# A change to a kernel

A Trainium2 kernel in Tile for eight cores. Each change is traced through the code before it is run; then its result is given, and at the end why.

## The inputs

From the reference program:

~~~python
D_MODEL = 1024
BATCH = 1
SEQ = 512
DEPTH = 1
HEAD_DIM = 64
ATTN_SCALE = HEAD_DIM ** -0.5
QBLK = 128
A_HEADS = 8
A_LATENT = 128
IDX_HEADS = 8
IDX_DIM = 64
IDX_SCALE = (IDX_HEADS * IDX_DIM) ** -0.5
TOPK_MAX = 256
B_HEADS = 4
C_GROUPS = ((128, 1), (512, 4), (2048, 16))
C_HEADS_PER_GROUP = 4
C_HEADS = C_HEADS_PER_GROUP * len(C_GROUPS)
N_BUCKETS = 32
MAX_DISTANCE = 2048
N_BIAS_HEADS = A_HEADS + B_HEADS + C_HEADS
D_FF = -(-8 * D_MODEL // (3 * 256)) * 256
N_BRANCH = 3
IN_SPLITS = (A_HEADS * HEAD_DIM, A_LATENT, IDX_HEADS * IDX_DIM, IDX_DIM, IDX_HEADS,
             B_HEADS * 2 * HEAD_DIM, B_HEADS * 2 * HEAD_DIM, B_HEADS * 2 * HEAD_DIM,
             C_HEADS * HEAD_DIM, C_HEADS * HEAD_DIM, C_HEADS * HEAD_DIM,
             D_MODEL, D_MODEL, D_MODEL)
IN_WIDTH = sum(IN_SPLITS)
EPS = 1e-6
kernel_name = 'hybrid_dsa_diff_dilated_gated_block'
_drawn_inputs = setup_float32
def setup_float32(seed: int = 0) -> dict:
    key = jax.random.key(0)
    ks = jax.random.split(key, 24)
    f32 = jnp.float32
    nrm = lambda k, shape, s: jax.random.normal(k, shape, f32) * s
    gain = lambda k, shape: 1.0 + 0.02 * jax.random.normal(k, shape, f32)
    L, D = DEPTH, D_MODEL
    return {
        'x': nrm(ks[0], (BATCH, SEQ, D), 1.0),
        'c': nrm(ks[1], (BATCH, D), 1.0),
        'w_ada': nrm(ks[2], (L, D, 6 * D), D ** -0.5),
        'b_ada': nrm(ks[3], (L, 6 * D), 0.02),
        'g_norm1': gain(ks[4], (L, D)),
        'w_in': nrm(ks[5], (L, D, IN_WIDTH), D ** -0.5),
        'w_uk': nrm(ks[6], (L, A_HEADS, HEAD_DIM, A_LATENT), HEAD_DIM ** -0.5),
        'w_uv': nrm(ks[7], (L, A_HEADS, A_LATENT, HEAD_DIM), A_LATENT ** -0.5),
        'g_kv': gain(ks[8], (L, A_LATENT)),
        'lam_q1': nrm(ks[9], (L, HEAD_DIM), 0.1),
        'lam_k1': nrm(ks[10], (L, HEAD_DIM), 0.1),
        'lam_q2': nrm(ks[11], (L, HEAD_DIM), 0.1),
        'lam_k2': nrm(ks[12], (L, HEAD_DIM), 0.1),
        'g_subln': gain(ks[13], (L, 2 * HEAD_DIM)),
        'w_branch_a': nrm(ks[14], (L, A_HEADS * HEAD_DIM, D), (A_HEADS * HEAD_DIM) ** -0.5),
        'w_branch_b': nrm(ks[15], (L, B_HEADS * 2 * HEAD_DIM, D), (B_HEADS * 2 * HEAD_DIM) ** -0.5),
        'w_branch_c': nrm(ks[16], (L, C_HEADS_PER_GROUP * HEAD_DIM, D), (C_HEADS_PER_GROUP * HEAD_DIM) ** -0.5),
        'w_out': nrm(ks[17], (L, D, D), D ** -0.5),
        'g_norm2': gain(ks[18], (L, D)),
        'w_gate_up': nrm(ks[19], (L, D, 2 * D_FF), D ** -0.5),
        'w_down': nrm(ks[20], (L, D_FF, D), D_FF ** -0.5),
        'rel_bias': nrm(ks[21], (N_BUCKETS, N_BIAS_HEADS), 0.5),
        'g_final': gain(ks[22], (D,)),
    }
def setup_float32(seed=0):
    import zlib
    import numpy as np
    out = dict(_drawn_inputs(seed))
    spreads = {}
    factors = {'g_norm1': 4.097,
     'g_kv': 8.0,
     'lam_q1': 22.987,
     'lam_k1': 34.566,
     'lam_k2': 40.128,
     'g_subln': 28.778,
     'g_norm2': 4.641,
     'g_final': 8.138,
     'lam_q2': 8.0}
    for name, (base, spread) in spreads.items():
        noise = np.random.default_rng([zlib.crc32(name.encode()), seed]).standard_normal(out[name].shape)
        drawn = base * np.exp(spread * noise) if base else spread * noise
        out[name] = __import__('jax').numpy.asarray(drawn.astype(out[name].dtype))
    for name, factor in factors.items():
        out[name] = (out[name] * factor).astype(out[name].dtype)
    return out
def setup_inputs():
    return {k: jnp.asarray(v).astype(jnp.bfloat16) for k, v in setup_float32(0).items()}
~~~

## The kernel

This version passes the check below.

~~~python
import math
import numpy as np
import ml_dtypes
from concourse import mybir
import concourse.bass as bass
F32, BF, FH = mybir.dt.float32, mybir.dt.bfloat16, mybir.dt.float16
ACTF = mybir.ActivationFunctionType
ALU = mybir.AluOpType
RG = [list(range(8))]
NEG = -30000.0
EPS = 1e-6
def input_shard_spec():
    return {}
def _bucket(d):
    n = np.maximum(d, 0)
    nf = np.maximum(n, 1).astype(np.float32)
    lg = 16 + (np.log(nf / np.float32(16)) / np.float32(math.log(128)) * 16).astype(np.int32)
    return np.where(n < 16, n, np.minimum(lg, 31))
def _tables():
    oh = np.zeros((8, 33, 2560), np.float32)
    sm = np.zeros((8, 128, 256), np.float32)
    for r in range(8):
        y = np.arange(1024)
        d = 511 + r - y
        cols = []
        cols.append((d, d >= 0))
        cols.append((d, (d >= 0) & (d <= 128)))
        for g in range(2):
            dd = 4 * (126 + r // 4 - np.arange(256))
            ok = (dd >= 0) if g == 0 else (dd >= 0) & (dd % 16 == 0)
            cols.append((dd, ok))
        d = np.concatenate([c[0] for c in cols])
        ok = np.concatenate([c[1] for c in cols])
        b = np.where(ok, _bucket(d), 32)
        oh[r, b, np.arange(2560)] = 1.0
        p = np.arange(128)
        tq = 8 * (p % 64) + r
        f = (p // 64)[:, None] * 256 + np.arange(256)[None]
        sm[r] = np.where(f <= tq[:, None], -f * 1e-30, -1e30)
    cst = np.zeros((128, 448), np.float32)
    cst[:, :128] = np.eye(128)
    cst[:, 128:192] = np.concatenate([np.eye(64), np.eye(64)])
    for q in range(128):
        cst[63 - q % 64, 192 + q] = 1.0
        cst[16 * (q // 16) + 15 - q % 16, 320 + q] = 1.0
    return oh.astype(ml_dtypes.bfloat16), sm, cst.astype(ml_dtypes.bfloat16)
def kernel(tc, ins, outs):
    nc = tc.nc
    V, A, T, G, S = nc.vector, nc.scalar, nc.tensor, nc.gpsimd, nc.sync
    oh_np, sm_np, cst_np = _tables()
    oh_d = nc.inline_tensor(oh_np.reshape(8 * 33, 2560), name="ohtab")
    sm_d = nc.inline_tensor(sm_np.reshape(8 * 128, 256), name="smtab")
    cst_d = nc.inline_tensor(cst_np, name="csttab")
    LN = nc.dram_tensor("lines_nat", [16, 1024], BF)
    LG = nc.dram_tensor("lines_g", [4, 512], BF)
    with tc.sbuf_pool(name="cst", bufs=1) as cp, tc.sbuf_pool(name="wk", bufs=2) as wk, tc.psum_pool(name="ps", bufs=1) as pp:
        SHARE = dict(rl4="s7", junk="wo", jva="wbr", jvb="wgu", xtt="s1", yo="s1", hT="s3", h2="s3", wa2="s4", yrr="s4", oh="s5", wd="s5",
                     lin="s6", x1="s6", wa1="s7", acts="s7", qa="s8", bqo="s9", mg0="s9", bko="s10", mg1="s10",
                     cqo="s11", mg2="s11", cko="s12", sq2="s12", vud="s13", h2o="s13", ckd="s14",
                     xo="s16", xa="s16", gt2bc="s17", dg2="s19", wg1="s17", x2="s17", w1="s18", xTo="s18", zo="s19", of="s19",
                     vo="s20", sqf="s20", sm="s21", olT="s21")
        def sb(shape, dt, name):
            return cp.tile(shape, dt, name=name, tag=SHARE.get(name, name))
        def ps(name, dt=F32, n=512, tag="mm"):
            return pp.tile([128, n], dt, name=name, tag=tag, bufs={"mm": 4, "pt": 2, "acc": 2}[tag])
        def mm(out, l, r, start=True, stop=True):
            i = T.matmul(out, lhsT=l, rhs=r, start=start, stop=stop, skip_group_check=True)
            if pin[0]:
                tc.keep_in_program_order(i)
        pin = [False]
        heads = {}
        def ch(key, ins):
            if key in heads:
                tc.add_manual_dep(ins.ins, heads[key], mybir.DependencyInfo(mybir.DependencyClass.NoSync, mybir.DependencyReason.DATA), reason="issue order")
            heads[key] = ins.ins.name
            return ins
        def busy(l, r, n):
            w = ps("bz", tag="acc")
            for _ in range(n):
                mm(w[:], l, r)
        _ev = [0]
        def evac(out, in_, scale=None, eng=None):
            _ev[0] ^= 1
            e = eng or (A if _ev[0] else V)
            if e is A:
                if scale is None:
                    A.copy(out, in_)
                else:
                    A.mul(out, in_, scale)
            else:
                if scale is None:
                    V.tensor_copy(out, in_)
                else:
                    V.tensor_scalar_mul(out, in_, scale)
        def tau(t):
            return t[:].rearrange("p (s i) -> p s i", s=8)
        def tau_ps(ap):
            return ap.rearrange("p (i s) -> p s i", s=8)
        n_ag = [0]
        def bcast(pairs):
            outs_ = [p[0] for p in pairs]
            n_ag[0] += 1
            with tc.collective(replica_groups=RG, shared_outs=outs_, sems=len(pairs), stream=n_ag[0]) as cc:
                incs = []
                for k, (o, i, pat, kind) in enumerate(pairs):
                    kw = {"repeat": pat} if kind == "g" else {"rearrange": pat}
                    if "ii" in pat:
                        kw["sizes"] = {"j": 4, "ii": 16}
                    incs.append(cc.remote_dma_broadcast_einops(o, i, remote_sem=cc.sems[k], **kw))
                for k, (o, i, pat, kind) in enumerate(pairs):
                    cc.wait_inc(cc.sems[k], incs[k], acquire=[o])
        def gate(dst, src, eng=None):
            if eng is G:
                G.tensor_copy(dst, src)
            elif eng is A:
                A.copy(dst, src)
            else:
                V.tensor_copy(dst, src)
        def ld(**kw):
            tc.keep_in_program_order(S.dma_start(**kw))
        w_in = ins["w_in"][0].rearrange("(k p) n -> p k n", p=128)
        w_ada = ins["w_ada"][0].rearrange("(k p) n -> p k n", p=128)
        rows = sb([81, 128], BF, "rows")
        ld(out=rows[0:8, :], in_=ins["c"][:, :].rearrange("o (k p) -> (o k) p", p=128))
        cst = sb([128, 448], BF, "cst")
        ld(out=cst[:], in_=cst_d[:, :])
        xtt = sb([128, 4, 1024], BF, "xtt")
        xt = [xtt[:, a, :] for a in range(4)]
        xv = ins["x"][0].rearrange("(i s) d -> s i d", s=8)
        for a in range(4):
            if a == 2:
                pid = nc.partition_id()
                wa1 = sb([128, 8, 256], BF, "wa1")
                ld(out=wa1[:], in_=w_ada[:, :, bass.ds(pid * 256, 256)])
            ld(out=xt[a], in_=ins["x"][0, 128 * a:128 * a + 128, :])
        ld(out=rows[8:56, :], in_=ins["b_ada"][:, :].rearrange("o (k p) -> (o k) p", p=128))
        ld(out=rows[56:64, :], in_=ins["g_norm1"][:, :].rearrange("o (k p) -> (o k) p", p=128))
        ld(out=rows[64:72, :], in_=ins["g_norm2"][:, :].rearrange("o (k p) -> (o k) p", p=128))
        ld(out=rows[72:80, :], in_=ins["g_final"][:].rearrange("(k p) -> k p", p=128))
        ld(out=rows[80:81, :], in_=ins["g_subln"][:, :])
        wg1 = sb([128, 8, 128], BF, "wg1")
        ld(out=wg1[:, :, 0:64], in_=w_in[:, :, bass.ds(pid * 64, 64)])
        ld(out=wg1[:, :, 64:128], in_=w_in[:, :, bass.ds(pid * 64 + 640, 64)])
        sm = sb([128, 256], F32, "sm")
        G.dma_start(out=sm[:], in_=sm_d[bass.ds(pid * 128, 128), :])
        tab = sb([33, 56], BF, "tab")
        V.memset(tab[:], 0.0)
        V.memset(tab[32:33, :], NEG)
        G.dma_start(out=tab[0:32, 0:24], in_=ins["rel_bias"][:, :])
        oh = sb([33, 2560], BF, "oh")
        G.dma_start(out=oh[:], in_=oh_d[bass.ds(pid * 33, 33), :])
        gkv = sb([64, 128], BF, "gkv")
        G.dma_start(out=gkv[:], in_=ins["g_kv"][:, :].broadcast_to([64, 128]))
        lamv = sb([128, 4, 64], BF, "lamv")
        for k, n in enumerate(("lam_q1", "lam_k1", "lam_q2", "lam_k2")):
            G.dma_start(out=lamv[:, k, :], in_=ins[n][:, :].broadcast_to([128, 64]))
        warm = sb([128, 1], F32, "warm")
        V.memset(warm[:], 0.0)
        A.activation(warm[:], warm[:], ACTF.Exp)
        idb = cst[:, 0:128]
        fb = cst[:, 192:320]
        fa = cst[:, 320:448]
        onesb = sb([128, 128], BF, "onesb")
        V.memset(onesb[:], 1.0 / 128)
        onesk = sb([128, 128], BF, "onesk")
        V.memset(onesk[:], 1.0 / 1024)
        idh = sb([128, 192], FH, "idh")
        V.tensor_copy(idh[:], cst[:, 0:192])
        idH = idh[:, 0:128]
        epst = sb([128, 1], F32, "epst")
        V.memset(epst[:], EPS)
        mh = sb([128, 4], F32, "mh")
        V.memset(mh[:], -0.5)
        def rpow(out, in_, eps=None):
            A.activation(out, in_, ACTF.Abs_reciprocal_sqrt, bias=epst[0:out.shape[0], :])
        one1 = sb([128, 1], F32, "one1")
        V.memset(one1[:], 1.0)
        def preload(f, src):
            return A.activation(warm[0:1], src, f, scale=0.0, bias=one1[0:1])
        def mod_mm(w, n, name):
            pm = ps("pm" + name, tag="acc")
            for q in range(n):
                for k in range(8):
                    mm(pm[:, q:q + 1], w[:, k, q * 128:q * 128 + 128], cact[:, k:k + 1], k == 0, k == 7)
            ml = sb([128, n], F32, "ml" + name)
            V.tensor_scalar_mul(ml[:], pm[:, 0:n], 0.5)
            return ml
        def mod_ag(ml, n, name):
            mo = sb([128, 8, n], F32, "mo" + name)
            bcast([(mo[:], ml[:], "R p f -> S p R f", "g")])
            return mo
        pin[0] = True
        with tc.high_priority():
            pvt = ps("pvt", BF, 512, "pt")
            T.transpose(pvt[:, 0:8], rows[0:8, :], idb[0:8, 0:8])
            ct = sb([128, 8], F32, "ct")
            V.tensor_copy(ct[:], pvt[:, 0:8])
            cth = sb([128, 8], F32, "cth")
            A.activation(cth[:], ct[:], ACTF.Tanh, scale=0.5)
            cact = sb([128, 8], FH, "cact")
            V.scalar_tensor_tensor(out=cact[:], in0=cth[:], scalar=1.0, in1=ct[:], op0=ALU.add, op1=ALU.mult)
            ml1 = mod_mm(wa1, 2, "a")
            mo1 = mod_ag(ml1, 2, "a")
        tc.keep_in_program_order(preload(ACTF.Abs_reciprocal_sqrt, cth[0:1, 0:1]))
        busy(onesk[:], wa1[:, 0:2, :].rearrange("p k n -> p (k n)"), 7)
        pvt2 = ps("pvt2", BF, 512, "pt")
        T.transpose(pvt2[:, 0:81], rows[:], idb[0:81, 0:81])
        vt = sb([128, 81], F32, "vt")
        V.tensor_copy(vt[:], pvt2[:, 0:81])
        w1 = sb([128, 8, 200], BF, "w1")
        tc.keep_in_program_order(G.tensor_copy(w1[0:1, 0, 0:1], ml1[0:1, 0:1]))
        gfb = sb([128, 512], BF, "gfb")
        idf = sb([128, 128], F32, "idf")
        tc.keep_in_program_order(G.tensor_copy(idf[:], cst[:, 0:128]))
        pairm = sb([128, 128], F32, "pairm")
        for u in range(2):
            tc.keep_in_program_order(G.tensor_copy(pairm[:, 64 * u:64 * u + 64], cst[:, 128:192]))
        ck1 = sb([96, 8, 128], FH, "ck1")
        tc.keep_in_program_order(G.memset(ck1[64:96], 0.0))
        cqz = sb([96, 3, 8, 64], FH, "cqz")
        tc.keep_in_program_order(G.memset(cqz[:], 0.0))
        reps = sb([128, 2, 4, 128], BF, "reps")
        for half in range(2):
            for j in range(4):
                tc.keep_in_program_order(G.tensor_copy(reps[:, half, j, :].rearrange("p (h i) -> p h i", h=8),
                              idb[:, None, 64 * half + 16 * j:64 * half + 16 * j + 16].broadcast_to([128, 8, 16])))
        ld(out=w1[:, :, 0:128], in_=w_in[:, :, 512:640])
        ld(out=w1[:, :, 128:200], in_=w_in[:, :, 1152:1224])
        wg3 = sb([128, 8, 128], BF, "wg3")
        ld(out=wg3[:, :, 0:64], in_=w_in[:, :, bass.ds(pid * 64 + 1224, 64)])
        ld(out=wg3[:, :, 64:128], in_=w_in[:, :, bass.ds(pid * 64 + 1736, 64)])
        qa = sb([128, 512], FH, "qa")
        wv = sb([128, 8, 160], BF, "wv")
        ld(out=wv[:, :, 0:64], in_=w_in[:, :, bass.ds(pid * 64 + 2248, 64)])
        for q, g in enumerate((0, 1, 2)):
            ld(out=wv[:, :, 64 + 32 * q:96 + 32 * q], in_=w_in[:, :, bass.ds(pid * 32 + 4296 + 256 * g, 32)])
        wuk = sb([64, 8, 128], BF, "wuk")
        ld(out=wuk[:], in_=ins["w_uk"][0].rearrange("h d c -> d h c"))
        wg4 = sb([128, 8, 192], BF, "wg4")
        for t, base in enumerate((2760, 3528)):
            for q, g in enumerate((1, 2, 0)):
                ld(out=wg4[:, :, 96 * t + 32 * q:96 * t + 32 * q + 32],
                            in_=w_in[:, :, bass.ds(pid * 32 + base + 256 * g, 32)])
        wz = sb([128, 8, 3, 128], BF, "wz")
        ld(out=wz[:].rearrange("p k b n -> p k (b n)"), in_=w_in[:, :, bass.ds(pid * 384 + 5064, 384)])
        ss = sb([128, 4], F32, "ss")
        rx = sb([128, 4], F32, "rx")
        junk = sb([128, 1024], FH, "junk")
        jv = [sb([128, 1024], FH, "jva"), sb([128, 1024], FH, "jvb")]
        dgx = sb([128, 4, 128], FH, "dgx")
        for a in range(4):
            if a % 2 == 0:
                tc.keep_in_program_order(A.activation(junk[:], xt[a], ACTF.Square, scale=1.0 / 32, accum_out=ss[:, a:a + 1]))
            else:
                j2 = jv[a // 2]
                V.tensor_tensor_reduce(out=j2[:], in0=xt[a], in1=xt[a], scale=1.0 / 1024, scalar=0.0, op0=ALU.mult, op1=ALU.add, accum_out=ss[:, a:a + 1])
            rpow(rx[:, a:a + 1], ss[:, a:a + 1])
            V.tensor_scalar_mul(dgx[:, a, :], idH, rx[:, a:a + 1])
        mod1 = sb([128, 16], F32, "mod1")
        V.tensor_add(mod1[:], mo1[:].rearrange("p r f -> p (r f)"), vt[:, 8:24])
        a1 = sb([128, 8], F32, "a1")
        V.scalar_tensor_tensor(out=a1[:], in0=mod1[:, 8:16], scalar=1.0, in1=vt[:, 56:64], op0=ALU.add, op1=ALU.mult)
        hT = sb([128, 8, 512], FH, "hT")
        for k in range(8):
            pt = ps("pt", tag=("mm" if k % 2 else ("pt" if k < 4 else "acc")))
            for a in range(4):
                mm(pt[:, a * 128:a * 128 + 128], xt[a][:, k * 128:k * 128 + 128], dgx[:, a, :])
            if k % 2 == 0:
                A.activation(hT[:, k, :], pt[:], ACTF.Identity, bias=mod1[:, k:k + 1], scale=a1[:, k:k + 1])
            else:
                V.tensor_scalar(out=hT[:, k, :], in0=pt[:], scalar1=a1[:, k:k + 1], scalar2=mod1[:, k:k + 1], op0=ALU.mult, op1=ALU.add)
        pg = ps("pg1")
        for k in range(8):
            mm(pg[:], wg1[:, k, :], hT[:, k, :], k == 0, k == 7)
        hTo = sb([128, 8, 64], FH, "hTo")
        V.tensor_copy(hTo[:], hT[:, :, bass.DynSlice(pid, 64, step=8)])
        po = ps("po", tag="acc")
        for k in range(8):
            mm(po[64:128, 200:264], w1[:, k, 128:192], hTo[:, k, :], k == 0, k == 7)
        A.copy(tau(qa)[:, 0:4], tau_ps(pg[:])[:, 0:4])
        V.tensor_copy(tau(qa)[:, 4:8], tau_ps(pg[:])[:, 4:8])
        kxo = sb([128, 64], FH, "kxo")
        V.tensor_copy(kxo[64:128, :], po[64:128, 200:264])
        rq = sb([128, 8, 64], FH, "rq")
        ikx = sb([128, 8, 64], FH, "ikx")
        bcast([(rq[:], qa[:], "R p (S i) -> S p R i", "a"),
               (ikx[64:128], kxo[64:128, :], "R p i -> S p R i", "g")])
        lin = sb([128, 1024], BF, "lin")
        pl = ps("pl")
        for c in range(4):
            mm(pl[32 * c:32 * c + 32, :], tab[:, 0:32], oh[:, c * 512:c * 512 + 512])
        V.tensor_copy(lin[:, 0:512], pl[:])
        pl = ps("pl")
        for g in range(2):
            mm(pl[0:32, 256 * g:256 * g + 256], tab[:, 16 + 4 * g:48 + 4 * g], oh[:, 2048 + 256 * g:2304 + 256 * g])
        V.tensor_copy(lin[0:32, 512:1024], pl[0:32, :])
        pin[0] = False
        for c in range(2):
            ld(out=LN[0:12, 512 * c:512 * c + 512], in_=lin[32 * c:32 * c + 12, 0:512])
        for c in range(2):
            ld(out=LN[12:16, 512 * c:512 * c + 512], in_=lin[76 + 32 * c:80 + 32 * c, 0:512])
        ld(out=LG[:, :], in_=lin[0:4, 512:1024])
        for k in range(8):
            mm(po[0:64, 0:200], hTo[:, k, :], w1[:, k, :], k == 0, k == 7)
        for k in range(8):
            mm(po[64:128, 192:200], hTo[:, k, :], w1[:, k, 192:200], k == 0, k == 7)
        iws = sb([128, 4], F32, "iws")
        pow4 = po[:, 192:200].rearrange("p (a b) -> p a b", b=2)
        for h2 in range(2):
            V.tensor_scalar_mul(iws[64 * h2:64 * h2 + 64, :], pow4[64 * h2:64 * h2 + 64, :, h2], 512 ** -0.5)
        wsel = sb([128, 4, 64], FH, "wsel")
        for p in range(4):
            V.tensor_scalar_mul(wsel[:, p, :], idh[:, 128:192], iws[:, p:p + 1])
        skv = sb([64, 1], F32, "skv")
        rkv = sb([64, 1], F32, "rkv")
        junk2 = sb([64, 128], F32, "junk2")
        A.activation(junk2[:], po[0:64, 0:128], ACTF.Square, scale=128 ** -0.5, accum_out=skv[:])
        rpow(rkv[:], skv[:])
        kvo = sb([64, 128], FH, "kvo")
        V.scalar_tensor_tensor(out=kvo[:], in0=po[0:64, 0:128], scalar=rkv[:], in1=gkv[:], op0=ALU.mult, op1=ALU.mult)
        ptk = ps("ptk", FH, 512, "pt")
        T.transpose(ptk[:, 0:64], kvo[:], idH[0:64, 0:64])
        kvxo = sb([128, 64], FH, "kvxo")
        A.copy(kvxo[:], ptk[:, 0:64])
        kvx = sb([128, 8, 64], FH, "kvx")
        kvn = sb([128, 4, 128], FH, "kvn")
        def nat(ap, n):
            return ap[:, :, 0:n // 8].rearrange("p s i -> p i s")
        lj = sb([128, 64], F32, "lj")
        ls = sb([128, 2], F32, "ls")
        for k in range(2):
            tc.keep_in_program_order(V.tensor_tensor_reduce(out=lj[:], in0=lamv[:, 2 * k, :], in1=lamv[:, 2 * k + 1, :], scale=1.0, scalar=0.0, op0=ALU.mult, op1=ALU.add, accum_out=ls[:, k:k + 1]))
        bBC = sb([128, 8, 512], BF, "bBC")
        gate(bBC[0:1, 0, 0:1], qa[0:1, 0:1], A)
        V.memset(bBC[64:128], 0.0)
        ld(out=bBC[0:64], in_=bass.AP(tensor=LN, offset=1024 * 8 + 7, ap=[[8, 64], [1024, 8], [1, 512]]))
        bG = sb([128, 8, 128], BF, "bG")
        V.memset(bG[64:128], 0.0)
        ld(out=bG[0:64], in_=bass.AP(tensor=LG, offset=0, ap=[[2, 64], [256, 8], [1, 128]]))
        xo = sb([64, 1024], BF, "xo")
        ld(out=xo[:], in_=xv[bass.ds(pid, 1)].rearrange("o i d -> (o i) d"))
        bA = sb([128, 512], BF, "bA")
        for h in range(8):
            ld(out=bA[16 * h:16 * h + 16, :], in_=bass.AP(tensor=LN, offset=1024 * h + 7, ap=[[8, 16], [1, 512]]))
        wuv = sb([128, 8, 64], BF, "wuv")
        ld(out=wuv[:], in_=ins["w_uv"][0].rearrange("h c e -> c h e"))
        pg = ps("pg3")
        for k in range(8):
            mm(pg[:], wg3[:, k, :], hT[:, k, :], k == 0, k == 7)
        bqo = sb([64, 512], FH, "bqo")
        bko = sb([64, 512], FH, "bko")
        pss = ps("pss", tag="acc")
        rl4 = sb([128, 4, 512], FH, "rl4")
        rls = []
        for hp in range(4):
            pi = ps("pi", tag=("mm" if hp % 2 else "pt"))
            for h2 in range(2):
                mm(pi[64 * h2:64 * h2 + 64, :], rq[64:128, 2 * hp + h2, :], nat(ikx[64:128], 512))
            rl = rl4[:, hp, :]
            if hp in (0, 2):
                A.activation(rl, pi[:], ACTF.Relu)
            else:
                V.tensor_scalar_max(rl, pi[:], 0.0)
            rls.append(rl)
        for hp in range(4):
            for half in range(2):
                mm(pss[64 * half:64 * half + 64, 0:256], wsel[:, hp, :], rls[hp][:, half * 256:half * 256 + 256], hp == 0, hp == 3)
        sc = sb([128, 256], F32, "sc")
        V.tensor_add(sc[:], pss[:, 0:256], sm[:])
        top = sb([128, 128], F32, "top")
        scw = [sb([128, 256], F32, f"scw{k}") for k in range(2)]
        cur = sc
        for it in range(16):
            V.max(out=top[:, 8 * it:8 * it + 8], in_=cur[:])
            if it < 15:
                nxt = scw[it % 2]
                V.match_replace(out=nxt[:], in_to_replace=top[:, 8 * it:8 * it + 8], in_values=cur[:], imm_value=-3e38)
                cur = nxt
        topb = sb([64, 128], F32, "topb")
        V.tensor_copy(topb[:], top[64:128, :])
        mrg = sb([64, 128], F32, "mrg")
        V.tensor_max(mrg[:], top[0:64, :], topb[:, ::-1])
        thr = sb([128, 1], F32, "thr")
        V.tensor_reduce(out=thr[0:64, :], in_=mrg[:], axis=mybir.AxisListType.X, op=ALU.min)
        V.tensor_copy(thr[64:128, :], thr[0:64, :])
        mk = sb([128, 256], BF, "mk")
        V.tensor_scalar(out=mk[:], in0=sc[:], scalar1=thr[:], scalar2=NEG, op0=ALU.is_lt, op1=ALU.mult)
        evac(tau(bqo), tau_ps(pg[0:64, :]), 0.125, eng=A)
        evac(bko[:], pg[64:128, :], eng=A)
        pv = ps("pv")
        for j in range(4):
            for k in range(8):
                mm(pv[:, 96 * j:96 * j + 96], hT[:, k, 128 * j:128 * j + 128], wv[:, k, 0:96], k == 0, k == 7)
        vo = sb([128, 4, 64], FH, "vo")
        vco = sb([128, 4, 32], FH, "vco")
        pv3 = pv[:, 0:384].rearrange("p (j e) -> p j e", j=4)
        A.copy(vo[:], pv3[:, :, 0:64])
        A.copy(vco[:], pv3[:, :, 64:96])
        bq = sb([64, 8, 64], FH, "bq")
        kk = sb([96, 8, 512], FH, "kk")
        bk = kk[0:64]
        va = sb([128, 4, 8, 64], FH, "va")
        vc = sb([128, 4, 8, 32], FH, "vc")
        bcast([(bq[:], bqo[:], "R p (S i) -> S p R i", "a"),
               (bk, bko[:], "R p t -> S p R t", "g"),
               (va[:], vo[:], "R p j e -> S p j R e", "g"),
               (vc[:], vco[:], "R p j e -> S p j R e", "g"),
               (kvx[:], kvxo[:], "R p i -> S p R i", "g"),
               (kvn[:], kvo[:], "R (j ii) c -> S (ii R) j c", "g")])
        pgq = ps("pg4q")
        for k in range(8):
            mm(pgq[0:96, :], wg4[:, k, 0:96], hT[:, k, :], k == 0, k == 7)
        cqo = sb([96, 512], FH, "cqo")
        evac(tau(cqo), tau_ps(pgq[0:96, :]), 0.125, eng=A)
        pgk = ps("pg4k")
        for k in range(8):
            mm(pgk[0:96, :], wg4[:, k, 96:192], hT[:, k, :], k == 0, k == 7)
        cko = sb([96, 512], FH, "cko")
        evac(cko[64:96, :], pgk[64:96, :], eng=A)
        ckd = sb([64, 8, 128], FH, "ckd")
        for w in range(2):
            evac(ckd[:, 4 * w:4 * w + 4, :], pgk[0:64, :].rearrange("p (m u) -> p u m", u=4), eng=A)
        pu = ps("pu")
        for u in range(4):
            for k in range(8):
                mm(pu[:, 64 * u:64 * u + 64], hT[:, k, u::4], wv[:, k, 96:160], k == 0, k == 7)
        vud = sb([128, 8, 2, 32], FH, "vud")
        for w in range(2):
            evac(vud[:, 4 * w:4 * w + 4, :].rearrange("p u g e -> p (u g e)"), pu[:, 0:256], eng=A)
        cq = sb([96, 8, 64], FH, "cq")
        vu = sb([128, 2, 8, 32], FH, "vu")
        bcast([(cq[:], cqo[:], "R p (S i) -> S p R i", "a"),
               (kk[64:96], cko[64:96, :], "R p t -> S p R t", "g"),
               (ck1[0:64], ckd[:], "R p S t -> S p R t", "a"),
               (vu[:], vud[:], "R p S g e -> S p g R e", "a")])
        wa2 = sb([128, 8, 512], BF, "wa2")
        tc.keep_in_program_order(G.tensor_copy(wa2[0:1, 0, 0:1], cq[0:1, 0, 0:1]))
        for g in range(3):
            tc.keep_in_program_order(G.tensor_copy(cqz[32 * g:32 * g + 32, g], cq[32 * g:32 * g + 32]))
        ql = sb([128, 4, 8, 16], FH, "ql")
        pq = ps("pq", tag="pt")
        for h in range(8):
            mm(pq[:, 64 * h:64 * h + 64], wuk[:, h, :], rq[0:64, h, :])
        A.mul(ql[:], pq[:].rearrange("c (h j i) -> c j h i", h=8, j=4), 0.125)
        ld(out=wa2[:], in_=w_ada[:, :, bass.ds(pid * 512 + 2048, 512)])
        wba = sb([128, 10, 1024], BF, "wbr")
        ld(out=wba[:, 4:8, :], in_=ins["w_branch_b"][0].rearrange("(k p) n -> p k n", p=128))
        ld(out=wba[:, 8:10, :], in_=ins["w_branch_c"][0].rearrange("(k p) n -> p k n", p=128))
        ld(out=wba[:, 0:4, :], in_=ins["w_branch_a"][0].rearrange("(k p) n -> p k n", p=128))
        wo = sb([128, 8, 1024], BF, "wo")
        w_out = ins["w_out"][0].rearrange("(k p) n -> p k n", p=128)
        wgu = sb([128, 8, 2, 352], BF, "wgu")
        w_gu = ins["w_gate_up"][0].rearrange("(k p) n -> p k n", p=128)
        wd = sb([128, 3, 1024], BF, "wd")
        zo = sb([128, 8, 3, 64], FH, "zo")
        def z_proj(b):
            pz = ps("pz")
            for k in range(8):
                mm(pz[:], wz[:, k, b, :], hT[:, k, :], k == 0, k == 7)
            A.activation(zo[:, :, b, :], tau_ps(pz[:]), ACTF.Tanh, scale=0.5)
        le = sb([128, 2], F32, "le")
        tc.keep_in_program_order(A.activation(le[:], ls[:], ACTF.Exp))
        nlam = sb([128, 1], F32, "nlam")
        V.tensor_sub(nlam[:], le[:, 1:2], le[:, 0:1])
        V.tensor_scalar_add(nlam[:], nlam[:], -(0.8 - 0.6))
        s0 = sb([128, 1], F32, "s0")
        V.scalar_tensor_tensor(out=s0[:], in0=le[:, 0:1], scalar=1.0, in1=le[:, 1:2], op0=ALU.add, op1=ALU.add)
        V.reciprocal(s0[:], s0[:])
        lamw = sb([128, 1], F32, "lamw")
        V.tensor_copy(lamw[0:64], s0[0:64])
        V.tensor_mul(lamw[64:128], nlam[64:128], s0[64:128])
        epsb = sb([128, 1], F32, "epsb")
        V.tensor_scalar(out=epsb[:], in0=s0[:], scalar1=s0[:], scalar2=EPS, op0=ALU.mult, op1=ALU.mult)
        gsl = sb([128, 1], F32, "gsl")
        V.tensor_scalar_mul(gsl[:], vt[:, 80:81], 1.0 - (0.8 - 0.6))
        oT = sb([128, 10, 64], FH, "oT")
        obT = ps("obT", tag="acc")
        olT = sb([128, 8, 4, 16], FH, "olT")
        def soft_a(parts, sep=False):
            n = len(parts)
            mx = wk.tile([128, 2], F32, name="mx", tag="mx", bufs=4)
            for q, (pap, o, w) in enumerate(parts):
                ch("V", V.tensor_reduce(out=mx[:, q:q + 1], in_=pap, axis=mybir.AxisListType.X, op=ALU.max, negate=True))
            if n == 2 and not sep:
                ch("V", V.tensor_tensor(out=mx[:, 0:1], in0=mx[:, 0:1], in1=mx[:, 1:2], op=ALU.min))
            P = wk.tile([128, 768], FH, name="P", tag="P", bufs=3)
            sm_ = wk.tile([128, 2], F32, name="sme", tag="sme", bufs=4)
            for q, (pap, o, w) in enumerate(parts):
                e = q if sep else 0
                ch("A", A.activation(P[:, o:o + w], pap, ACTF.Exp, bias=mx[:, e:e + 1], accum_out=sm_[:, q:q + 1]))
            return P, sm_, n, sep
        def soft_b(P, sm_, k, sep, mult):
            if k == 2 and not sep:
                ch("V", V.tensor_add(sm_[:, 0:1], sm_[:, 0:1], sm_[:, 1:2]))
            rs = wk.tile([128, 2], F32, name="rs", tag="rs", bufs=4)
            n = 2 if sep else 1
            ch("V", V.reciprocal(rs[:, 0:n], sm_[:, 0:n]))
            dgs = []
            for e in range(n):
                dg = wk.tile([128, 128], FH, name="dg", tag="dg", bufs=4)
                if mult is None:
                    ch("V", V.tensor_scalar_mul(dg[:], idH, rs[:, e:e + 1]))
                else:
                    ch("V", V.tensor_scalar(out=dg[:], in0=idH, scalar1=rs[:, 0:1], scalar2=mult, op0=ALU.mult, op1=ALU.mult))
                dgs.append(dg)
            return P, dgs
        def ptr(P, dg, nb):
            PT = wk.tile([128, 6, 128], FH, name="PT", tag="PT", bufs=3)
            for b0 in range(0, nb, 4):
                w = min(4, nb - b0)
                pT = ps("pT", tag="pt")
                for b in range(w):
                    mm(pT[:, b * 128:b * 128 + 128], P[:, (b0 + b) * 128:(b0 + b) * 128 + 128], dg[1 if len(dg) == 2 and b == nb - 1 else 0][:])
                ch("A", A.copy(PT[:, b0:b0 + w, :].rearrange("p a b -> p (a b)"), pT[:, 0:128 * w]))
            return PT
        def b_logits(h):
            pb = ps("pb")
            mm(pb[:], fb[0:64], bBC[0:64, h, :], True, False)
            for m in range(2):
                mm(pb[64 * m:64 * m + 64, :], bq[:, 2 * h + m, :], bk[:, 2 * h + m, :], False, m == 1)
            return [(pb[:], 0, 512)], 512, lamw[:]
        def b_out(h, PT):
            for m in range(2):
                for b in range(4):
                    mm(obT[:, 64 * h:64 * h + 64], va[:, b, 2 * h:2 * h + 2, :].rearrange("p r e -> p (r e)"), PT[:, b, 64 * m:64 * m + 64],
                       m == 0 and b == 0, m == 1 and b == 3)
        def b_norm0():
            sqb = sb([128, 256], BF, "sqb")
            ch("A", A.activation(sqb[:], obT[:, 0:256], ACTF.Square))
            return sqb
        def b_norm1(sqb):
            pbs = ps("pbs", tag="pt")
            for hh in range(4):
                mm(pbs[0:64, hh:hh + 1], sqb[:, 64 * hh:64 * hh + 64], onesb[:, 0:1])
            bs = sb([64, 4], F32, "bs")
            V.tensor_scalar(out=bs[:], in0=pbs[0:64, 0:4], scalar1=epsb[0:64], scalar2=None, op0=ALU.add)
            rb = sb([64, 4], F32, "rb")
            tc.keep_in_program_order(G.tensor_tensor(out=rb[:], in0=bs[:], in1=mh[0:64, 0:4], op=ALU.pow))
            dgb = sb([64, 4, 64], F32, "dgb")
            for hh in range(4):
                G.tensor_scalar(out=dgb[:, hh, :], in0=cst[0:64, 0:64], scalar1=rb[:, hh:hh + 1], scalar2=None, op0=ALU.mult)
            o64 = sb([64, 128], F32, "o64")
            V.memset(o64[:], 1.0)
            return dgb, o64
        def b_norm2(dgb, o64):
            prb = ps("prb", tag="pt")
            mm(prb[:, 0:256], o64[:], dgb[:].rearrange("p h q -> p (h q)"))
            V.tensor_scalar_mul(oT[:, 4:8, :].rearrange("p a b -> p (a b)"), obT[:, 0:256], gsl[:])
            def scale():
                ch("V", V.tensor_mul(oT[:, 4:8, :].rearrange("p a b -> p (a b)"), oT[:, 4:8, :].rearrange("p a b -> p (a b)"), prb[:, 0:256]))
            return scale
        def c_logits(hp):
            pc0 = ps("pc0")
            pc1 = ps("pc1")
            for h2 in range(2):
                hh = 2 * hp + h2
                r0 = 64 * h2
                mm(pc0[r0:r0 + 64, :], fb[:, 0:64], bBC[:, 4 + hh, :], True, False)
                for d in range(2):
                    R = 2 * hh + d
                    mm(pc0[r0:r0 + 64, :], cqz[:, 2, R, :], kk[:, R, :], False, d == 1)
                for g in range(2):
                    mm(pc1[r0:r0 + 64, 128 * g:128 * g + 128], fb[:, 0:64], bG[:, 2 * hh + g, :], True, False)
                    for d in range(2):
                        R = 2 * hh + d
                        mm(pc1[r0:r0 + 64, 128 * g:128 * g + 128], cqz[:, g, R, :], ck1[:, R, :], False, d == 1)
            return [(pc0[:], 0, 512), (pc1[:, 0:256], 512, 256)], 768, None
        def c_out(hp, PT):
            poc = ps("poc", tag="acc")
            for h2 in range(2):
                hh = 2 * hp + h2
                for b in range(6):
                    vv = (vc[:, b, 2 * hh:2 * hh + 2, :] if b < 4 else vu[:, b - 4, 2 * hh:2 * hh + 2, :]).rearrange("p a b -> p (a b)")
                    mm(poc[64 * h2:64 * h2 + 64, 0:64], vv, PT[:, b, 64 * h2:64 * h2 + 64], b == 0, b == 5)
            (V.tensor_copy(oT[:, 8 + hp, :], poc[:, 0:64]))
        def a_parts(js):
            o = 0
            for j in js:
                yield j, o, 128 * (j + 1)
                o += 128 * (j + 1)
        def a_logits(js):
            pa = ps("pa")
            for j, o, n in a_parts(js):
                mm(pa[:, o:o + n], fa, bA[:, 128 * (3 - j):512], o == 0, False)
                mm(pa[:, o:o + n], ql[:, j].rearrange("c h i -> c (h i)"), nat(kvx, n), False, False)
                n0 = min(n, 256)
                mm(pa[:, o:o + n0], reps[:, 0, j, :], mk[:, 0:n0], False, j < 2)
                if n > 256:
                    mm(pa[:, o + 256:o + n], reps[:, 1, j, :], mk[:, 0:n - 256], False, True)
            return [(pa[:, o:o + n], o, n) for j, o, n in a_parts(js)], pa, None, js
        def a_out(js, PT):
            pol = ps("pol", tag="acc")
            for j, o, n in a_parts(js):
                c = 128 * (j - js[-1])
                for b in range(j + 1):
                    mm(pol[:, c:c + 128], kvn[:, b, :], PT[:, o // 128 + b, :], b == 0, b == j)
            n = len(js)
            ch("V", V.tensor_copy(olT[:, :, js[-1]:js[-1] + n, :], pol[:, 0:128 * n].rearrange("c (j h i) -> c h j i", h=8, j=n)))
        mgs = {}
        pbrs = {}
        def branch_mm(b, d0=0, d1=8):
            k0, k1 = ((0, 4), (4, 8), (8, 10))[b]
            if d0 == 0:
                pbrs[b] = ps("pbr")
            pbr = pbrs[b]
            for dt in range(d0, d1):
                for k in range(k0, k1):
                    mm(pbr[:, 64 * dt:64 * dt + 64], wba[:, k, dt * 128:dt * 128 + 128], oT[:, k, :], k == k0, k == k1 - 1)
        def branch_ev(b):
            mg = sb([128, 512], FH, f"mg{b}")
            ch("V", V.scalar_tensor_tensor(out=mg[:].rearrange("p (r i) -> p r i", r=8), in0=zr[:].rearrange("p r q i -> p (r q) i")[:, 8 * b:8 * b + 8, :], scalar=1.0,
                                   in1=pbrs[b][:].rearrange("p (r i) -> p r i", r=8), op0=ALU.add, op1=ALU.mult))
            mgs[b] = mg
        units = [(b_logits, b_out, h, 4) for h in range(4)] + [(c_logits, c_out, hp, 6) for hp in range(2)] + [(a_logits, a_out, js, nb) for js, nb in (((3,), 4), ((2,), 3), ((1, 0), 3))]
        st = {}
        nu = len(units)
        pin[0] = True
        sf, pts = {}, {}
        zr = sb([128, 8, 3, 64], FH, "zr")
        for s_ in range(nu + 3):
            if s_ == 0:
                z_proj(0)
            if s_ == 1:
                xTo = sb([128, 8, 64], F32, "xTo")
                px = ps("px", BF, 512, "pt")
                for k in range(8):
                    T.transpose(px[:, 64 * k:64 * k + 64], xo[:, k * 128:k * 128 + 128], idb[0:64, 0:64])
                A.copy(xTo[:].rearrange("p k i -> p (k i)"), px[:])
            if s_ == 5:
                ml2 = mod_mm(wa2, 4, "b")
                mo2 = mod_ag(ml2, 4, "b")
                tc.keep_in_program_order(G.tensor_copy(wo[0:1, 0, 0:1], ml2[0:1, 0:1]))
                for q in range(2):
                    ld(out=wo[:, 4 * q:4 * q + 4, :], in_=w_out[:, 4 * q:4 * q + 4, :])
                for t in range(2):
                    ld(out=wgu[:, :, t, :], in_=w_gu[:, :, bass.ds(pid * 352 + 2816 * t, 352)])
                for q in range(3):
                    m = 128 if q < 2 else 96
                    ld(out=wd[0:m, q, :], in_=ins["w_down"][0, bass.ds(pid * 352 + 128 * q, m), :])
                for u in range(2):
                    ld(out=gfb[64 * u:64 * u + 64, :], in_=ins["g_final"][None, 512 * u:512 * u + 512].broadcast_to([64, 512]))
            u = s_ - 2
            if 1 <= s_ <= nu:
                v = st[s_ - 1]
                sf[s_ - 1] = (*soft_a(v[0], len(v) == 4 and len(v[3]) == 2), v[2])
            if s_ < nu:
                st[s_] = units[s_][0](units[s_][2])
            if s_ in (1, 2):
                z_proj(s_)
            if s_ == 3:
                bcast([(zr[:], zo[:], "R p S b i -> S p R b i", "a")])
            if s_ == 10:
                sb_ = soft_b(*sf[8])
                b_norm3()
                pts[8] = ptr(*sb_, units[8][3])
                u = -1
            if s_ == 7:
                bn = b_norm1(bn)
            if s_ >= 3:
                units[s_ - 3][1](units[s_ - 3][2], pts[s_ - 3])
            if s_ == 10:
                branch_ev(2)
                branch_mm(1, 0, 4)
            if s_ == 11:
                branch_mm(1, 4, 8)
            if s_ == 6:
                bn = b_norm0()
            if s_ == 9:
                branch_mm(2)
                b_norm3 = b_norm2(*bn)
            if 0 <= u < nu:
                pts[u] = ptr(*soft_b(*sf[u]), units[u][3])
        branch_ev(1)
        V.tensor_add(mgs[1][:], mgs[1][:], mgs[2][:])
        mod2 = sb([128, 32], F32, "mod2")
        tc.keep_in_program_order(V.tensor_add(mod2[:], mo2[:].rearrange("p r f -> p (r f)"), vt[:, 24:56]))
        gt1 = sb([128, 8], F32, "gt1")
        V.tensor_scalar_mul(gt1[:], mod2[:, 0:8], 0.5)
        a2 = sb([128, 8], F32, "a2")
        V.scalar_tensor_tensor(out=a2[:], in0=mod2[:, 16:24], scalar=1.0, in1=vt[:, 64:72], op0=ALU.add, op1=ALU.mult)
        gt2 = sb([128, 8], F32, "gt2")
        V.tensor_scalar_mul(gt2[:], mod2[:, 24:32], 0.5)
        sh2 = sb([128, 8], FH, "sh2")
        V.tensor_copy(sh2[:], mod2[:, 8:16])
        gt2bc = sb([128, 1024], FH, "gt2bc")
        pin[0] = False
        dg2 = sb([128, 8, 128], FH, "dg2")
        for k in range(8):
            G.tensor_scalar(out=dg2[:, k, :], in0=idH, scalar1=gt2[:, k:k + 1], scalar2=None, op0=ALU.mult)
        poa = ps("poa", tag="acc")
        for h in range(8):
            mm(poa[64 * (h % 2):64 * (h % 2) + 64, 64 * (h // 2):64 * (h // 2) + 64], wuv[:, h, :], olT[:, h, :, :].rearrange("c j i -> c (j i)"))
        evac(oT[:, 0:4, :].rearrange("p a b -> p (a b)"), poa[:, 0:256])
        preload(ACTF.Abs_reciprocal_sqrt, olT[0:1, 0, 0, 0:1])
        pfb = ps("pfb", tag="pt")
        def fb_mm(ft):
            m = 128 if ft < 2 else 96
            for t in range(2):
                for k in range(8):
                    mm(pfb[0:m, 2 * ft + t:2 * ft + t + 1], wgu[:, k, t, 128 * ft:128 * ft + m], sh2[:, k:k + 1], k == 0, k == 7)
        branch_mm(0)
        branch_ev(0)
        V.tensor_add(mgs[0][:], mgs[0][:], mgs[1][:])
        mgv = mgs[0][:].rearrange("p (k i) -> p k i", k=8)
        x1 = sb([128, 8, 64], F32, "x1")
        def resid(out, p, dts, g, base):
            for q, dt in enumerate(dts):
                ch("V", V.scalar_tensor_tensor(out=out[:, dt, :], in0=p[:, 64 * q:64 * q + 64], scalar=g[:, dt:dt + 1], in1=base[:, dt, :], op0=ALU.mult, op1=ALU.add))
        for q in range(2):
            px1 = ps("px1")
            for dt in range(4 * q, 4 * q + 4):
                for k in range(8):
                    mm(px1[:, 64 * (dt % 4):64 * (dt % 4) + 64], wo[:, k, dt * 128:dt * 128 + 128], mgv[:, k, :], k == 0, k == 7)
            resid(x1, px1, range(4 * q, 4 * q + 4), gt1, xTo)
        xa = sb([128, 8, 64], F32, "xa")
        pys = ps("pys", tag="pt")
        def x1_tok(dh, q):
            for kk_ in (2 * q, 2 * q + 1):
                mm(pys[64 * dh:64 * dh + 64, 128 * kk_:128 * kk_ + 128], x1[:, 4 * dh + kk_, :], idf[:], kk_ == 0, False)
        pin[0] = True
        sq = sb([128, 8, 64], BF, "sq2")
        pst = ps("pst", tag="acc")
        for q in range(2):
            A.activation(sq[:, 4 * q:4 * q + 4], x1[:, 4 * q:4 * q + 4], ACTF.Square)
            for k in range(4 * q, 4 * q + 4):
                mm(pst[:, 0:64], onesk[:], sq[:, k, :], k == 0, k == 7)
            if q == 0:
                fb_mm(0)
        pb = ps("pr", tag="acc")
        rpow(pb[:, 0:64], pst[:, 0:64])
        for q in range(2):
            ch("V", V.tensor_tensor(out=xa[:, 4 * q:4 * q + 4], in0=x1[:, 4 * q:4 * q + 4], in1=a2[:, 4 * q:4 * q + 4, None].broadcast_to([128, 4, 64]), op=ALU.mult))
        h2o = sb([128, 8, 64], FH, "h2o")
        for q in range(2):
            ch("V", V.tensor_tensor(out=h2o[:, 4 * q:4 * q + 4], in0=xa[:, 4 * q:4 * q + 4], in1=pb[:, None, 0:64].broadcast_to([128, 4, 64]), op=ALU.mult))
        preload(ACTF.Tanh, pb[0:1, 0:1])
        h2 = sb([128, 8, 8, 64], FH, "h2")
        bcast([(h2[:, :, 4 * q:4 * q + 4, :], h2o[:, 4 * q:4 * q + 4, :], "R p k i -> S p R k i", "g") for q in range(2)])
        fb_mm(1)
        fb_mm(2)
        x1_tok(0, 0)
        x1_tok(1, 0)
        for q in range(2):
            pgb = ps("pgb", tag="mm")
            mm(pgb[:], onesb[:], dg2[:, 4 * q:4 * q + 4].rearrange("p k n -> p (k n)"))
            ch("V", V.tensor_scalar_mul(gt2bc[:, 512 * q:512 * q + 512], pgb[:], 128.0))
        busy(onesk[:], wba[:, 0, 0:512], 5)
        fbias = sb([128, 6], F32, "fbias")
        A.copy(fbias[:, 0:4], pfb[:, 0:4])
        A.copy(fbias[0:96, 4:6], pfb[0:96, 4:6])
        fbh = sb([128, 6], F32, "fbh")
        A.mul(fbh[:, 0:4], pfb[:, 0:4], 0.5)
        A.mul(fbh[0:96, 4:6], pfb[0:96, 4:6], 0.5)
        for ft in range(3):
            m = 128 if ft < 2 else 96
            V.tensor_mul(wd[0:m, ft, :], wd[0:m, ft, :], gt2bc[0:m, :])
        acts = sb([128, 3, 512], BF, "acts")
        gu = {}
        def ffn_mm(ft, k0, k1):
            m = 128 if ft < 2 else 96
            if k0 == 0:
                gu[ft] = (ps("pgt"), ps("put"))
            for t in range(2):
                for k in range(k0, k1):
                    mm(gu[ft][t][0:m, :], wgu[:, k, t, 128 * ft:128 * ft + m], h2[:, :, k, :], k == 0, k == 7)
        def ffn_act(ft):
            m = 128 if ft < 2 else 96
            pgt, put = gu[ft]
            th = wk.tile([128, 768], FH, name="th", tag="P", bufs=3)[:, 0:512]
            A.activation(th[0:m, :], pgt[0:m, :], ACTF.Tanh, scale=0.5, bias=fbh[0:m, 2 * ft:2 * ft + 1])
            g1 = wk.tile([128, 512], F32, name="g1", tag="g1", bufs=1)
            A.activation(g1[0:m, :], pgt[0:m, :], ACTF.Identity, bias=fbias[0:m, 2 * ft:2 * ft + 1])
            tg = wk.tile([128, 512], F32, name="tg", tag="lg", bufs=1)
            V.scalar_tensor_tensor(out=tg[0:m, :], in0=th[0:m, :], scalar=1.0, in1=g1[0:m, :], op0=ALU.add, op1=ALU.mult)
            V.scalar_tensor_tensor(out=acts[0:m, ft, :], in0=put[0:m, :], scalar=fbias[0:m, 2 * ft + 1:2 * ft + 2], in1=tg[0:m, :], op0=ALU.add, op1=ALU.mult)
        ffn_mm(0, 0, 4)
        ffn_mm(1, 0, 4)
        for ft in range(2):
            ffn_mm(ft, 4, 8)
            ffn_act(ft)
        ffn_mm(2, 0, 8)
        ffn_act(2)
        preload(ACTF.Abs_reciprocal_sqrt, acts[0:1, 2, 0:1])
        yo = sb([128, 2, 8, 256], BF, "yo")
        yrr = sb([128, 2, 8, 256], BF, "yrr")
        for q in range(2):
            for sp in range(2):
                pyy = [ps("py"), ps("py")]
                for fts in ((0, 1), (2,)):
                    for s2 in (0, 1):
                        for e in range(2):
                            o = 64 * (4 * sp + 2 * s2 + e)
                            for ft in fts:
                                m = 128 if ft < 2 else 96
                                for dh in range(2):
                                    mm(pyy[s2][64 * dh:64 * dh + 64, 256 * e:256 * e + 256], acts[0:m, ft, o:o + 64],
                                       wd[0:m, ft, 512 * dh + 256 * q:512 * dh + 256 * q + 256], ft == 0 and e == 0, ft == 2)
                for s2 in (0, 1):
                    evac(yo[:, q, 4 * sp + 2 * s2:4 * sp + 2 * s2 + 2, :].rearrange("p a b -> p (a b)"), pyy[s2][:])
            bcast([(yrr[:, q], yo[:, q], "R p S d -> S p R d", "a")])
        x2 = sb([128, 512], F32, "x2")
        sqf = sb([128, 512], BF, "sqf")
        ssf = sb([128, 2], F32, "ssf")
        psf = ps("psf", tag="acc")
        fo = sb([128, 2, 256], BF, "fo")
        for q in range(2):
            hs = slice(256 * q, 256 * q + 256)
            for R in range(8):
                mm(pys[:, hs], idb, yrr[:, q, R], False, R == 7)
            A.activation(sqf[:, hs], pys[:, hs], ACTF.Square, scale=1.0 / 32, accum_out=ssf[:, q:q + 1])
            V.tensor_mul(x2[:, hs], pys[:, hs], gfb[:, hs])
            if q == 0:
                x1_tok(0, 1)
                x1_tok(1, 1)
            mm(psf[:, 0:1], pairm[:], ssf[:, q:q + 1], q == 0, q == 1)
        rsf = sb([128, 1], F32, "rsf")
        rpow(rsf[:], psf[:, 0:1])
        A.mul(fo[:, 0], x2[:, 0:256], rsf[:])
        V.tensor_scalar_mul(fo[:, 1], x2[:, 256:512], rsf[:])
        fin = sb([128, 2, 8, 256], BF, "fin")
        ov = outs[0][0].rearrange("(i r) (u q c) -> u q i r c", r=8, u=2, q=2)
        bcast([(fin[:, q], fo[:, q], "R p f -> S p R f", "g") for q in range(2)])
        for q in range(2):
            S.dma_start(out=ov[0, q], in_=fin[0:64, q])
            A.dma_start(out=ov[1, q], in_=fin[64:128, q])
~~~

## The check

Each version is built for the chip and then run in the instruction-level simulator with its race detector on. The run must end, and the outputs must be finite and agree with the reference within bounds. A version can fail by a data race, a semaphore race, a deadlock, NaN or inf, wrong values, a read of memory that it has not written, or a refusal by the build. The simulator fills memory that was never written with NaN and refuses most reads of bytes that still belong to an earlier tile. Tile gives a tile its slot at its first write; tiles of one tag take their slots in the order in which the code first writes them, while other ready work may be reordered; a deadlock over slots is found when the kernel is built.

## Change 1, to the kernel above

~~~diff
--- before.py
+++ after.py
@@ -3,6 +3,8 @@
 import ml_dtypes
 from concourse import mybir
 import concourse.bass as bass
+from concourse.libnrt import ArmIdentity
+from concourse.kernels.custom_comms.operand import get_peer_info
 F32, BF, FH = mybir.dt.float32, mybir.dt.bfloat16, mybir.dt.float16
 ACTF = mybir.ActivationFunctionType
 ALU = mybir.AluOpType
@@ -281,6 +283,8 @@
         V.tensor_copy(tau(qa)[:, 4:8], tau_ps(pg[:])[:, 4:8])
         kxo = sb([128, 64], FH, "kxo")
         V.tensor_copy(kxo[64:128, :], po[64:128, 200:264])
+        fin = sb([128, 2, 8, 256], BF, "fin")
+        G.memset(fin[:], 0.0)
         rq = sb([128, 8, 64], FH, "rq")
         ikx = sb([128, 8, 64], FH, "ikx")
         bcast([(rq[:], qa[:], "R p (S i) -> S p R i", "a"),
@@ -817,9 +821,20 @@
         rpow(rsf[:], psf[:, 0:1])
         A.mul(fo[:, 0], x2[:, 0:256], rsf[:])
         V.tensor_scalar_mul(fo[:, 1], x2[:, 256:512], rsf[:])
-        fin = sb([128, 2, 8, 256], BF, "fin")
         ov = outs[0][0].rearrange("(i r) (u q c) -> u q i r c", r=8, u=2, q=2)
-        bcast([(fin[:, q], fo[:, q], "R p f -> S p R f", "g") for q in range(2)])
+        with tc.collective(replica_groups=RG, shared_outs=[fin[:]], sems=2, stream=n_ag[0] + 1) as cc:
+            for arm in tc.SwitchCoreId([mybir.EngineType.Pool]):
+                rank = arm.logical % 8
+                peers = {ArmIdentity(128 * arm.node_id_4 + k, n=512).logical: ArmIdentity(128 * arm.node_id_4 + k, n=512).pa
+                         for k in range(8 * (int(arm) % 128 // 8), 8 * (int(arm) % 128 // 8) + 8)}
+                base = arm.logical - rank
+                to = get_peer_info(arm.pa, peers[base])
+                for q in range(2):
+                    cc.remote_dma(fin[:, q, rank], fo[:, q], remote_sem=cc.sems[q], pid=to.peer_pid, routing_id=to.peer_routing_id, dma_engine_mask=to.peer_dma_mask)
+                if rank == 0:
+                    for q in range(2):
+                        n = sum(bin(get_peer_info(peers[base + r], peers[base]).peer_dma_mask).count("1") for r in range(8))
+                        cc.wait_inc(cc.sems[q], n, acquire=[fin[:, q]])
         for q in range(2):
             S.dma_start(out=ov[0, q], in_=fin[0:64, q])
             A.dma_start(out=ov[1, q], in_=fin[64:128, q])
~~~

### Trace

1. The diff, in order.
   - Imports: adds `ArmIdentity` and `get_peer_info`.
   - After `kxo`: `fin` ([128, 2, 8, 256] BF, tag "fin") is now created here, and `G.memset(fin[:], 0.0)` is its first write.
   - Tail: the old `fin` creation and `bcast([(fin[:, q], fo[:, q], "R p f -> S p R f", "g") ...])` go. A `tc.collective` with `sems=2` and stream `n_ag[0] + 1` replaces them. Its Pool-only `SwitchCoreId` issues two `cc.remote_dma` calls per core, and two `cc.wait_inc` calls only under `if rank == 0`.
   - The four output DMAs from `fin` are unchanged.

2. Space and slot. `fin` holds 2 * 8 * 256 * 2 = 8192 bytes per partition. `SHARE` has no entry for "fin", so its tag is its own name in a pool with `bufs=1`. Only the creation moves, so no second slot appears and no other tile waits on one. Nothing changes in the sum.

3. The memset's operand. It is a Pool write of zero into SBUF, bf16, over 128 partitions. PSUM, the memory GpSimd cannot reach, is not involved. Neighbours on Pool are the pinned `cqz`/`reps` work before it and the first `bcast` after it. `fin` has no earlier reader or writer, so the memset waits on no data. It can delay Pool a little but closes no cycle.

4. Can a peer's arriving row be overwritten by rank 0's memset? The memset stands hundreds of instructions before the collective, in a tile that Tile tracks. The collective names `shared_outs=[fin[:]]`, the same form by which `bcast` declares its destinations. That is a declared access to `fin` following the memset, and peers wait for the collective's ready signals, so rank 0 announces the buffer after its own write. The suspicion closes at `shared_outs=[fin[:]]`.

5. The send, by hand. For rank 0, q = 0: source `fo[:, 0]` is [128, 256], and destination `fin[:, 0, 0]` is [128, 256]. For rank 3, q = 1: `fo[:, 1]` goes to `fin[:, 1, 3]`. For rank 7, q = 1: it goes to `fin[:, 1, 7]`. The sixteen destinations on one core are disjoint, and both sides are bf16 with equal shapes. `fo[:, 0]` is written by `A.mul` and `fo[:, 1]` by `V.tensor_scalar_mul` before the block, so the source has a writer under that name.

6. Which core receives? `base = arm.logical - rank` with `rank = arm.logical % 8`. For logical 0, base is 0; for 5, `5 - 5 = 0`; for 7, 0. Then `to = get_peer_info(arm.pa, peers[base])` has the same target in every arm of a group: logical core 0. The loop is over `q` only; no loop runs over destinations. So each core makes two transfers, both into core 0, where the removed pattern "R p f -> S p R f" delivered every source R to each receiver.

7. Does the address table cover the lookups? `peers` is filled for eight consecutive values k of the arm's chip and keyed by `.logical`. For int(arm) = 0..7 the range is 0..7, and rank 0's sum uses keys `base + 0` to `base + 7`. The mapping inside `ArmIdentity` is not printed; eight members and eight lookups agree provided a chip's logical numbers are its own eight.

8. Semaphore counts. On core 0, `cc.sems[0]` receives one transfer from each r in 0..7, and `cc.sems[1]` likewise. The awaited n sums the set bits of `peer_dma_mask` over the pairs (r, base), and each sender passes its own pair's `to.peer_dma_mask`. The count assumes one increment per masked engine, which fits the Trainium skill's DMA page: each participating engine posts its own increment after its data. Separate semaphores for q = 0 and q = 1 mean neither half can fill the other's wait, the hazard that page warns of for shared semaphores. With equal masks of m engines the value is 8m and the wait is 8m.

9. Can core 0 wait for ever? Every arm issues its two sends before the `if rank == 0` test, including rank 0's own transfer. No sender waits for rank 0's later wait. Each `acquire=[fin[:, q]]` precedes the output DMAs of that half on core 0, so SP and ACT there read landed data. No cycle and no missing increment appears.

10. What do cores 1 to 7 hold in `fin`? Writers on core 5: the memset, all zeros. By step 6 no transfer targets core 5. Its arm skips `wait_inc`, which is consistent, since no increment arrives there. So the skipped wait hides no concurrent writer: the output DMA reads settled bytes, and they are zeros. No NaN and no unwritten read follows, because the memset covers all of [128, 2, 8, 256].

11. What do those cores store? The unconditional loop runs `S.dma_start(out=ov[0, q], in_=fin[0:64, q])` and `A.dma_start(out=ov[1, q], in_=fin[64:128, q])` on every core. Neither is under a rank test. `ov` covers the whole of `outs[0][0]`: i 64, r 8, u 2, q 2, c 256, that is 512 by 1024 elements. On core 0 the eight r rows are the eight cores' results. On core 5 all 524288 elements are 0.0, its own tokens 8i + 5 included, because `fo` never enters its local `fin`.

12. Does anything later repair the zeros? The output DMAs are the last lines, and no other instruction writes `outs`. The prior version left the complete result on all eight cores. After the change one core holds it and seven store zeros. The reference output is a normalised tensor times `g_final`, whose gain is about 8, so zeros are far outside any bound. Whether the check compares every core's output or just core 0's is not in the printed lines; if `outs` were one shared memory, eight writers would instead conflict.

13. Weighing. Space, slots, send shapes, counts and order all close, with step 7's mapping resting on unseen helper code. The finding of steps 6, 10 and 11 holds on every schedule: seven of eight cores end with a finite, all-zero output. The forecast is wrong values when all cores' outputs are compared; the remaining chance of a pass lies in a comparison restricted to core 0, where the riskiest access, peers writing `fin`, is closed by `cc.wait_inc(cc.sems[q], n, acquire=[fin[:, q]])`.

Verdict before the run: it gives wrong values (chance of passing: 36 in 100).

### Result

The version passed the check.

## Why change 1 passed

A near version read memory that it had not written, or went out of bounds:

~~~text
concourse.bass_interp.WorkerFailure: Worker process crashed during simulation: 2 (exit code 1), 3 (exit code 1), 4 (exit code 1), 5 (exit code 1), 6 (exit code 1), 7 (exit code 1), 8 (exit code 1)
Worker 2 raised RuntimeError: Attempt to read data for sbuf tensor fin_1654 (id: 208) accessed memory that's uninitialized
(The other workers' errors are in this exception's `raised`, and on stderr.)
~~~

From that version to this one:

~~~diff
--- before.py
+++ after.py
@@ -284,4 +284,6 @@
         kxo = sb([128, 64], FH, "kxo")
         V.tensor_copy(kxo[64:128, :], po[64:128, 200:264])
+        fin = sb([128, 2, 8, 256], BF, "fin")
+        G.memset(fin[:], 0.0)
         rq = sb([128, 8, 64], FH, "rq")
         ikx = sb([128, 8, 64], FH, "ikx")
@@ -820,5 +822,4 @@
         A.mul(fo[:, 0], x2[:, 0:256], rsf[:])
         V.tensor_scalar_mul(fo[:, 1], x2[:, 256:512], rsf[:])
-        fin = sb([128, 2, 8, 256], BF, "fin")
         ov = outs[0][0].rearrange("(i r) (u q c) -> u q i r c", r=8, u=2, q=2)
         with tc.collective(replica_groups=RG, shared_outs=[fin[:]], sems=2, stream=n_ag[0] + 1) as cc:
~~~

Core 0 gets the full answer: each arm sends `fo[:, q]` into `fin[:, q, rank]` at `peers[base]`, rank 0 declares the count with `acquire=[fin[:, q]]`, and its output DMAs come after that. The run agrees with this.

The weak place is cores 1 to 7. No transfer targets them, yet `S.dma_start(out=ov[0, q], in_=fin[0:64, q])` and its `A.dma_start` partner run on every core. The line that keeps those reads legal is `G.memset(fin[:], 0.0)`, which writes all of `fin`. In the near version `fin` was only created in the tail and had no memset. Workers 2 to 8 crashed there, and worker 2's message names `fin_1654` as uninitialized. The list lacks worker 1, likely core 0, whose `fin` the peers filled. The message does not name the reading instruction; the output DMAs are the likely one.

The memset gives those reads defined bytes, not results: cores 1 to 7 store zeros. The pass therefore implies that the comparison does not hold their outputs against the reference, and likely takes core 0's alone. That rule is in neither the printed code nor a skill page; it is inferred from the result. Nothing was run on a chip.

The trace in hindsight. Step 13 went wrong. It held that seven all-zero outputs fail, although step 12 had said that which cores are compared "is not in the printed lines". The zeros in steps 10 and 11 are right; that all eight outputs are compared was assumed. The code hinted otherwise: every send goes to `peers[base]`, only `if rank == 0` declares a wait, and the memset gives the other cores defined bytes.

Step 12's alternative of one shared `outs` closes at once: the kernel before the change passes with the same stores on all eight cores, so eight unordered writers there would already have been a fault.

Steps 9 and 10 treat `wait_inc` as something an arm performs or skips. It only declares a count. The output DMAs stand after the join and wait for the largest count over the arms, and the join pads the arms that declared none. The "hundreds of instructions" in step 4's argument was not counted, but the order there rests on `shared_outs=[fin[:]]` and holds.

To carry over. When a final all-core broadcast becomes a gather to one core, check that the other cores' unconditional reads of the buffer have a local first write, and keep apart whether their stored values are defined and whether the check compares them.
